# A change to a kernel

A Trainium2 kernel in raw Bass. Each change is traced through the code before it is run; then its result is given, and at the end why.

## The inputs

From the reference program:

~~~python
D_MODEL = 1024
BATCH = 1
SEQ = 512
DEPTH = 1
CTX_LEN = 256
GRID_W = 64
ROPE_THETA = 10000.0
NORM_EPS = 1e-6
Q_BLOCK = 128
A_HEADS = 4
A_HEAD_DIM = 64
A_WIDTH = A_HEADS * 2 * A_HEAD_DIM
B_HEADS = 8
B_NOPE = 64
B_ROPE = 32
B_VDIM = 64
B_Q_RANK = 256
B_KV_RANK = 128
B_WIDTH = B_HEADS * B_VDIM
MIX_WIDTH = A_WIDTH + B_WIDTH
IN_WIDTH = 3 * A_WIDTH + B_Q_RANK + B_KV_RANK + B_ROPE
SPLIT_POINTS = (A_WIDTH, 2 * A_WIDTH, 3 * A_WIDTH, 3 * A_WIDTH + B_Q_RANK,
                3 * A_WIDTH + B_Q_RANK + B_KV_RANK)
FFN_HIDDEN = -(-8 * D_MODEL // (3 * 256)) * 256
DEPTH_2 = 2
HEAD_DIM = 64
A_HEADS_2 = 8
A_KV_HEADS = 2
NB_KH_MAX = 8
NB_KW = 16
C_HEADS = 16
C_KV_HEADS = 2
C_WINDOW = 128
D_FF = 2816
CONV_W = 3
LN_EPS = 1e-5
RMS_EPS = 1e-6
NEG = -1e30
DN_ALPHA = (2 * DEPTH_2) ** 0.25
DN_BETA = (8 * DEPTH_2) ** -0.25
N_EVEN = (DEPTH_2 + 1) // 2
N_ODD = DEPTH_2 // 2
A_Q = A_HEADS_2 * HEAD_DIM
A_KV = A_KV_HEADS * HEAD_DIM
B_W = B_HEADS * HEAD_DIM
def setup_inputs(seed=0):
    out = dict(first_inputs(seed))
    for name, value in second_inputs(seed + 1).items():
        if name != "x":
            out[name + "_2"] = value
    return out
def setup_inputs(seed=0):
    import zlib
    import numpy as np
    out = dict(_drawn_inputs(seed))
    spreads = {}
    factors = {'b_ada': 4.52,
     'q_a_norm': 8.0,
     'kv_a_norm': 8.0,
     'w_q_up': 2.722,
     'diff_lambda': 4.334,
     'diff_subln': 6.333,
     'ctx_2': 5.414,
     'ada_b_2': 5.933,
     'ev_q_gain_2': 8.0,
     'ev_k_gain_2': 8.0,
     'ev_rpb_2': 8.0,
     'od_sink_2': 8.0,
     'ffn_conv_b_2': 8.0}
    for name, (base, spread) in spreads.items():
        noise = np.random.default_rng([zlib.crc32(name.encode()), seed]).standard_normal(out[name].shape)
        drawn = base * np.exp(spread * noise) if base else spread * noise
        out[name] = __import__('jax').numpy.asarray(drawn.astype(out[name].dtype))
    for name, factor in factors.items():
        out[name] = (out[name] * factor).astype(out[name].dtype)
    return out
~~~

## The kernel

This version passes the check below. Parts that the changes do not touch are left out, as marked.

~~~python
import math
from contextlib import ExitStack
import numpy as np
import concourse.bass as bass
from concourse import mybir
F32 = mybir.dt.float32
F32R = mybir.dt.float32r
ALU = mybir.AluOpType
ACT = mybir.ActivationFunctionType
AX = mybir.AxisListType
P = 128
D = 1024
# ... lines 13 to 15 left out
ALPHA = 4 ** 0.25
LAM_INIT = 0.8 - 0.6 * math.exp(0.0)
S_B = 96 ** -0.5
# ... lines 19 to 26 stand in the diff
RR = {}
_n = 0
for _name, _w in (("lam", 256), ("qg", 64), ("kg", 64), ("sink", 16)):
    RR[_name] = (_n, _n + _w)
    _n += _w
NROW = _n
KK = {}
_n = 0
for _name, _w in (("ident", 128), ("ones", 128), ("mlo", 128), ("mhi", 128), ("cos", 256), ("sin", 256),
                  ("cosb", 128), ("sinb", 128)):
    KK[_name] = (_n, _n + _w)
    _n += _w
NCON = _n
# ... lines 40 to 42 left out
    def up(self, key=0):
        self.n += self.unit
        self.at[key] = self.n
        return self.sem, self.unit
# ... lines 47 to 51 left out
    def wait_ge(self, sem, value):
        if value > self.had.get(sem.name, 0):
            self.had[sem.name] = value
            self.e.wait_ge(sem, value)
class Count:
    def wait_ge(self, *a, **k):
        return self
# ... lines 59 to 87 left out
class Kit:
    def __init__(self, nc, t, out, ctx):
# ... lines 90 to 106 left out
        self.COLS = sb("COLS", NCOL)
        self.ROWS = sb("ROWS", NROW)
        self.CON = sb("CON", NCON)
# ... lines 110 to 112 left out
        self.NLT = sb("NLT", 4)
        self.PS = ctx.enter_context(nc.psum_tensor("PS", [P, 8, 512], F32))
        self.att, self.split_att, self.ff = [], [], []
        for L in range(3):
# ... lines 117 to 137 left out
            self.ff.append(F)
        self.sigs = []
        def sig(name, unit=1):
            s = Sig(ctx.enter_context(nc.semaphore(name)), unit)
            self.sigs.append(s)
            return s
# ... lines 144 to 149 stand in the diff
        self.rope_in = sig("rope_in", 16)
        self.old_in, self.spilled, self.lg_in, self.nb_in = sigs("old_in", 6), sigs("spilled", 6), sigs("lg_in", 2), sigs("nb_in", 4)
# ... lines 152 to 161 left out
        self.pe_pt = sig("pe_pt")
        self.pe_side = sig("pe_side")
        self.pe_inv = sig("pe_inv")
        self.pe_out = sig("pe_out")
# ... lines 166 to 171 left out
        self.dv_rstd = sig("dv_rstd")
        self.dv_norm = sig("dv_norm")
# ... lines 174 to 179 left out
        self.dv_lam = sig("dv_lam")
# ... lines 181 to 189 left out
        self.dv_p = sig("dv_p")
# ... lines 191 to 209 left out
        self.ac_sq = sig("ac_sq")
# ... lines 211 to 218 left out
        self.ac_ptc = sig("ac_ptc")
        self.ac_sink = sig("ac_sink")
        self.ac_inv = sig("ac_inv")
        self.ac_out = sig("ac_out")
# ... lines 223 to 241 left out
        self.ident, self.ones = self.con("ident"), self.con("ones")
        self.bank = {}
    def cols(self, name, i=0, n=None):
        a, b = CC[name]
        return self.COLS[:, a + i:(a + i + n) if n else b]
    def rows(self, name):
        return self.ROWS[:, RR[name][0]:RR[name][1]]
    def con(self, name):
        return self.CON[:, KK[name][0]:KK[name][1]]
    def x(self, tt):
        return self.X[:, tt * 1024:(tt + 1) * 1024]
# ... lines 253 to 283 left out
        tt = WOUT_TT[L][i]
# ... lines 285 to 342 left out
    def reg(self, L, a, b, c=None):
        v = self.att[L]["REG"][:, a:b]
        return v if c is None else v.rearrange("p (c t) -> p c t", c=c)
    def small(self, kind, i, j=0, n=1):
        a = {"att": (0, 4, 16), "rms": (64, 4, 6), "ln": (88, 17, 6), "head": (190, 24, 2), "sub": (88, 48, 1),
             "b": (190, 6, 8), "lam": (250, 2, 1)}[kind]
        o = a[0] + a[1] * (i % a[2]) + j
        return self.SM[:, o:o + n]
# ... lines 351 to 370 left out
    def fed_work(self, L, f, c):
        T = len(TURNED[L][f][1]) * P
# ... lines 373 to 398 left out
    def acts(self, L, us):
        out, off = [], 0
        for _, tts in GROUPS[L]:
            T = len(tts) * P
# ... lines 403 to 417 left out
    def scores(self, name, n):
        if name == "B":
            b = 2 * (n % 2)
            return self.PS[:, b:b + 2, :].rearrange("p b n -> p (b n)")
        b, o = 3 * (n // 2 % 2), n % 2 * 768
        return self.PS[:, b:b + 3, :].rearrange("p b n -> p (b n)")[:, o:o + 768]
# ... lines 424 to 456 left out
TURNED = [[(0, LAT[:2]), (0, LAT[2:])], [(0, LAT), (1, CTX)], [(0, LAT[:2]), (0, LAT[2:])]]
# ... lines 458 to 497 left out
def sync_program(k, e, w):
    t = k.t
    free = [[] for _ in range(6)]
    ada_free = [[], []]
    count = [0]
    def load(L, slot, key, src, a, b):
        for s in free[slot]:
            w.wait_ge(*s)
        e.dma_start(k.ring(L, slot, a, b), src).then_inc(*k.ring_in[slot].up(key))
# ... lines 507 to 557 left out
    def first(h):
        kind, c0, n, _ = PROJ[0][0]
        load(0, h, (0, 0), wk(t[W_IN[0]], 4 * h, 4, c0, n), 4, n)
        free[h] = [k.dv_plo((0, 0, h, 1))]
# ... lines 562 to 571 stand in the diff
        free[2 + 2 * g] = [k.pe_proj(("qup", g, 5))]
        load(0, 3 + 2 * g, ("kvup", g), wk(t["w_kv_up"], 0, 1, 512 * g, 512), 1, 512)
        free[3 + 2 * g] = [k.pe_proj(("kvup", g, 5))]
# ... lines 575 to 594 left out
def tensor_program(k, e, w):
    PS, ident, ones = k.PS, k.ident, k.ones
    rot = {"set": list(range(8)), "n": 0}
    freed = [[] for _ in range(8)]
# ... lines 599 to 601 left out
        k.bank[key] = b
# ... lines 603 to 610 left out
    def ada(first, last):
        rows = []
        for i in range(first, last):
            layer, j, _ = ADA[i]
# ... lines 615 to 621 stand in the diff
                    w.wait_ge(*k.dv_ada((i, 7, v)))
                    for r in range(4):
                        m = e.matmul(PS[32 * r:32 * r + 32, b, 0:256], ones[:, 0:32], a[:, 256 * r:256 * r + 256], start=True, stop=True)
                    m.then_inc(*k.pe_ada_rows.up((i, v)))
                    freed[b] = [k.dv_ada_rows((i, v))]
                    rows.append((i, v, layer, j))
# ... lines 628 to 640 left out
    def ada_columns(rows):
        for i, v, layer, j in rows:
            b = take(("ada", i, v))
            w.wait_ge(*k.dv_ada_rows((i, v)))
            for h in range(2):
                m = e.transpose(PS[:, b, h * P:(h + 1) * P], k.ACC[:, v * 1024 + h * P:v * 1024 + (h + 1) * P], ident)
            m.then_inc(*k.pe_ada.up((i, v)))
            freed[b] = [k.dv_mod((layer, v, j))]
        rows.clear()
    def step(bg, n=1):
# ... lines 651 to 657 stand in the diff
                w.wait_ge(*k.x_ready(L, tt))
                m = e.transpose(PS[:, b, i * P:(i + 1) * P], k.x(tt)[:, c * P:(c + 1) * P], ident)
            m.then_inc(*k.pe_xt.up((L, vec, c)))
            freed[b] = [k.dv_ht((L, vec, c)) if c % 2 else k.ac_ht((L, vec, c))]
    def turn_ahead(L):
        vec, tts = (1, CTX) if L == 1 else (0, LAT)
# ... lines 664 to 686 left out
    def turn(L, u, kind, tt):
        base = scratch(L, u)
        if kind == "b":
            if tt >= 2:
                w.wait_ge(*k.ac_plain((L, u, "cq")))
                b = take(("cq", u))
                for i in range(2):
                    m = e.transpose(PS[:, b, i * P:(i + 1) * P], k.X[:, base + i * P:base + (i + 1) * P], ident)
                m.then_inc(*k.pe_turn.up(("cq", u)))
                freed[b] = [k.dv_turned(("cq", u))]
            w.wait_ge(*k.ac_plain((L, u, "ckv")))
            b = take(("turn", L, u))
            e.transpose(PS[:, b, 0:P], k.X[:, base + 512:base + 640], ident).then_inc(*k.pe_turn.up((L, u)))
            freed[b] = [k.dv_turned((L, u))]
            return
        w.wait_ge(*tile_done(k, L, u, kind, tt))
        b = take(("turn", L, u))
        for i in range(1 if kind == "kva" else 4):
            m = e.transpose(PS[:, b, i * P:(i + 1) * P], k.X[:, base + i * P:base + (i + 1) * P], ident)
        m.then_inc(*k.pe_turn.up((L, u)))
        freed[b] = [k.dv_turned((L, u)) if turned_by_dve(L, u) else k.ac_turned((L, u))]
# ... lines 708 to 797 left out
    class Att:
# ... lines 799 to 813 left out
        def turn(self, i, at, ready):
            T = PS[:, 4:6, :].rearrange("p b n -> p (b n)")
            Pt = k.att[0]["HT"][:, at * 768:(at + 1) * 768]
            for h, a in enumerate((0, 4)):
                w.wait_ge(*ready)
                prior = self.item.get(("turned", h))
                if prior is not None:
                    w.wait_ge(*(k.dv_ptc((self.name, prior)) if h else k.ac_ptc((self.name, prior))))
                for c in range(a, min(6, a + 4)):
                    m = e.transpose(T[:, c * P:(c + 1) * P], Pt[:, c * P:(c + 1) * P], ident)
                m.then_inc(*k.pe_pt.up((self.name, i, h)))
                self.item[("turned", h)] = i
        def out_pair(self, p, n_p, vs):
# ... lines 827 to 831 left out
            for j in range(2):
                w.wait_ge(*k.ac_ptc((self.name, 2 * p + j)))
# ... lines 834 to 839 left out
            m.then_inc(*k.pe_out.up((self.name, p)))
# ... lines 841 to 846 left out
    class PairAtt:
        def __init__(self, name, L, n_p, n_pt):
            self.name, self.n_p, self.n_pt, self.HT = name, n_p, n_pt, k.att[L]["HT"]
        def free(self, b):
            for s in freed[b]:
                w.wait_ge(*s)
        def scores(self, i):
            QT, KT = k.reg(0, 0, 2048, 4), k.reg(0, 2048, 5120, 4)
            h, c, b = i // 4, i % 4 * P, 3 * (i % 2)
            rows = [slice(64 * s, 64 * s + 64) for s in range(2)]
            for x in range(3):
                self.free(b + x)
            for j, o, n, q, kt in big_pair([QT[r, h, c:c + P] for r in rows], [[KT[r, h, :]] for r in rows]):
                if (j, o) == (1, 0):
                    w.wait_ge(*k.pe_side((self.name, i)))
                m = e.matmul(k.scores(self.name, 2 * i + j)[:, o:o + n], q, kt, start=True, stop=True)
                if (j, o) == (0, 512):
                    m.then_inc(*k.pe_side.up((self.name, i)))
# ... lines 865 to 891 stand in the diff
        N = len(items)
        def free(b):
            for s in freed[b]:
                w.wait_ge(*s)
# ... lines 896 to 913 left out
        def turn(p, u):
            unit = turned_units(items[p])[u]
            for r in range(2):
                free(5 + r)
            for i, (j, o) in enumerate(unit):
                w.wait_ge(*k.ac_exp((L, p, j)))
                for r in range(2):
                    q = slice(64 * r, 64 * r + 64)
                    m = e.transpose(PS[:, 5 + r, 64 * i:64 * i + 64], k.p_place(L, p, j)[q, o:o + P], ident[q, q])
            m.then_inc(*k.pe_pt.up((L, p, u)))
            freed[5], freed[6] = [k.ac_ptc((L, p, u))], [k.dv_ptc((L, p, u))]
# ... lines 925 to 932 left out
        def result(p):
# ... lines 934 to 937 left out
            for c in range(n):
                w.wait_ge(*k.ac_ptc((L, p, c // 4)))
# ... lines 940 to 943 left out
            m.then_inc(*k.pe_out.up((L, p)))
# ... lines 945 to 1009 left out
    def ffn(L, bg):
# ... lines 1011 to 1058 left out
        def up(pi, gi, wh, wl):
            T = len(groups[gi][1]) * P
            for j in range(2):
                b = take(("up", L, pi, gi, j))
                out = PS[:, b, 0:T] if L == 1 else PS[:, b, :].rearrange("p (f t) -> p f t", f=2)
                for c in range(8):
                    w.wait_ge(*k.dv_wlo((L, pi, c // 4)))
                    m = three(out, wh, wl, j, c, k.fed_group(L, "HH", gi, c), k.fed_group(L, "HL", gi, c))
                m.then_inc(*k.pe_up.up((L, pi, gi, j)))
            up_freed(pi, gi)
# ... lines 1069 to 1133 left out
    def rows(j):
        w.wait_ge(*k.ac_cs())
        for kk in range(8):
            w.wait_ge(*k.part_in[4 * j + kk // 2]())
# ... lines 1138 to 1140 left out
                if kk == 7:
                    m.then_inc(*k.pe_shift.up((j, h)))
            if (j, kk) == (0, 1):
# ... lines 1144 to 1150 stand in the diff
            m = e.transpose(PS[:, bs[c // 4], 2 * c:2 * c + 2], k.ACC[r, j * 1024 + c * P:j * 1024 + (c + 1) * P], ident[r, r])
        m.then_inc(*k.pe_shift.up(("columns", j)))
        for b in bs:
            freed[b] = [k.dv_mod((0, 0, j))]
    first_heads = PairAtt("A", 0, 6, 2)
    row_banks = [[take(("row", j, h)) for h in range(2)] for j in range(2)]
    for j in range(2):
        freed[row_banks[j][0]], freed[row_banks[j][1]] = [k.ac_row(j)], [k.dv_row(j)]
# ... lines 1159 to 1171 left out
    bg = ada(1, 4)
    step(bg, 8)
# ... lines 1174 to 1188 stand in the diff
    def turn_up(n):
        q = up_unit(n)[1] < 4
        w.wait_ge(*(k.pl_rope(("up", n)) if q else k.pl_kr(("up", n))))
        w.wait_ge(*(k.ac_plain(("up", n)) if q else k.dv_bank(("up", n))))
        b = take(("turn", "up", n))
# ... lines 1194 to 1197 left out
        freed[b] = [k.dv_turned(("up", n)) if n % 2 else k.ac_turned(("up", n))]
# ... lines 1199 to 1204 left out
        freed[b] = [k.ac_cat(tt)]
    w.wait_ge(*k.dv_turned((0, 11)))
    for n in range(20):
        g, i, tt = up_unit(n)
# ... lines 1209 to 1220 left out
        freed[b] = [k.ac_plain(("up", n))]
# ... lines 1222 to 1299 left out
    _, pi, kind, tt = UNITS[L][u]
# ... lines 1301 to 1358 left out
        if tt in (3, 4):
# ... lines 1360 to 1369 left out
        for tt in CTX:
# ... lines 1371 to 1392 left out
        for tt in (3, 2, 4, 5):
# ... lines 1394 to 1455 left out
    return tt in LAT[1:3]
# ... lines 1457 to 1470 left out
def vector_program(k, e, w):
    PS, X = k.PS, k.X
# ... lines 1473 to 1533 left out
    def variance(key, ss, a, inv, eps):
        e.tensor_scalar(a, ss, inv, eps, ALU.mult, ALU.add).then_inc(*k.dv_var.up(key))
    def root_inverse(key, a, r):
        w.wait_ge(*k.ac_root(key))
        e.reciprocal(r, a).then_inc(*k.dv_rstd.up(key))
# ... lines 1539 to 1583 left out
    def head_norm(L, u, src, n, gain, base, width, dst, perm):
# ... lines 1585 to 1587 left out
        w.wait_ge(*k.ac_sq(key))
# ... lines 1589 to 1593 left out
        e.tensor_tensor(heads(xg, n), heads(src, n), bc_mid(gain, n), ALU.mult).then_inc(*k.dv_bank.up(key))
        w.wait_ge(*k.dv_bank(key))
        w.wait_ge(*k.dv_rstd(key))
        if perm:
            e.tensor_tensor(dst, xg.rearrange("p (s j d) -> p s j d", s=2, j=4),
                            r.rearrange("p (s j) -> p s j", s=2).unsqueeze(3).to_broadcast([P, 2, 4, 64]),
                            ALU.mult).then_inc(*k.dv_head.up(key))
        else:
# ... lines 1602 to 1607 stand in the diff
                    m = e.tensor_scalar(k.latents()[0][:, i, (tt - 2) * P:(tt - 1) * P],
                                        k.ps(("cq", u))[:, i * P:(i + 1) * P], k.cols("qan", i, 1), None, ALU.mult)
                m.then_inc(*k.dv_turned.up(("cq", u)))
            w.wait_ge(*k.pe_turn((L, u)))
            e.tensor_scalar(k.latents()[1][:, tt * P:(tt + 1) * P], k.ps(("turn", L, u))[:, 0:P], k.cols("kvn"), None,
                            ALU.mult).then_inc(*k.dv_turned.up((L, u)))
        elif turned_by_dve(L, u):
            dst, scale = turned_to(k, L, u)
            nch = 1 if kind == "kva" else 4
            src = k.ps(("turn", L, u))[:, 0:nch * P].rearrange("p (c t) -> p c t", c=nch)
            w.wait_ge(*k.pe_turn((L, u)))
            if scale is None:
                e.tensor_copy(dst, src).then_inc(*k.dv_turned.up((L, u)))
            else:
                e.tensor_scalar(dst, src, scale, None, ALU.mult).then_inc(*k.dv_turned.up((L, u)))
    def projected(L, u, kind, tt):
# ... lines 1624 to 1630 left out
        elif kind == "b":
            i = u - 6
            if tt >= 2:
                w.wait_ge(*k.ac_sq((L, u, "cq")))
                variance((L, u, "cq"), k.small("b", i, 0), k.small("b", i, 1), 1.0 / 256, 1e-6)
                root_inverse((L, u, "cq"), k.small("b", i, 1), k.small("b", i, 2))
            w.wait_ge(*k.ac_sq((L, u, "ckv")))
# ... lines 1638 to 1670 left out
    def last_rms(tt):
        g = len(CHUNKS[0]) - 1
        rms(("fin", tt), tt, [x_added(k, 0, g, h, tt) for h in range(2)] + [k.lg_in[0](("f", 0))], k.ff[0]["LG"][:, 0:1024])
    def project(L, bg=iter(())):
        have, late, n = set(), [], 0
        if L == 0:
# ... lines 1677 to 1682 stand in the diff
            for c in range(4):
                turned_low(L, vec, c)
            split(L, 0, 1)
# ... lines 1686 to 1726 left out
    def largest(name, n, nk):
        e.tensor_reduce(k.small("att", n), k.scores(name, n)[:, 0:nk], AX.X, ALU.max, negate=True).then_inc(*k.dv_max.up((name, n)))
    def first_maxima(i):
        w.wait_ge(*k.pe_score(("A", i)))
# ... lines 1731 to 1734 left out
    def total_inverse(name, n):
        w.wait_ge(*k.ac_exp((name, n)))
        e.reciprocal(k.small("att", n, 2), k.small("att", n, 1)).then_inc(*k.dv_rstd.up((name, n)))
    def normal(name, L, n, nk, n_p):
        p = k.att[L]["HT"][:, n % n_p * 768:n % n_p * 768 + nk]
        total_inverse(name, n)
        w.wait_ge(*k.dv_rstd((name, n)))
        e.tensor_scalar(p, p, k.small("att", n, 2), None, ALU.mult).then_inc(*k.dv_p.up((name, n)))
    def mix(i):
        ta, r2, rho = k.small("att", 2 * i, 1), k.small("att", 2 * i + 1, 2), k.small("att", 2 * i + 1, 3)
        pa, pb = k.a_place(2 * i), k.a_place(2 * i + 1)
        w.wait_ge(*k.ac_exp(("A", 2 * i + 1)))
        both = k.small("att", 2 * i, 0, 8).rearrange("p (n j) -> p n j", n=2)
        e.reciprocal(both[:, :, 2], both[:, :, 1]).then_inc(*k.dv_rstd.up(("A", i)))
        w.wait_ge(*k.dv_rstd(("A", i)))
        e.tensor_scalar(rho, r2, ta, k.NLT[:, 0:1], ALU.mult, ALU.mult).then_inc(*k.dv_rstd.up(("A", i, "rho")))
        w.wait_ge(*k.dv_rstd(("A", i, "rho")))
        e.scalar_tensor_tensor(out=pa, in0=pb, scalar=rho, in1=pa, op0=ALU.mult, op1=ALU.add).then_inc(*k.dv_p.up(("A", i)))
    def pt_tail(name, L, n, nkt, n_p, n_pt):
# ... lines 1754 to 1756 left out
        w.wait_ge(*k.pe_pt((name, n, 1)))
        if n >= n_pt:
            w.wait_ge(*k.pe_out((name, (n - n_pt) // 2)))
        e.tensor_copy(k.att[L]["HT"][:, o + 512:o + nkt * P], PS[:, k.turned_banks(name) + 1, 0:nkt * P - 512]).then_inc(*k.dv_ptc.up((name, n)))
# ... lines 1761 to 1855 left out
    def rms(key, tt, ready, gain=None, src=None):
# ... lines 1857 to 1948 left out
        for i, tt in enumerate(WOUT_TT[L]):
# ... lines 1950 to 1988 left out
    def ffn(L, bg):
# ... lines 1990 to 2017 left out
        def after(tt):
            g = len(chunks) - 1
            ready = [x_added(k, L, g, h, tt) for h in range(2)]
# ... lines 2021 to 2060 left out
        def last_scaled(tt):
            key, x, lg = ("f", 2, tt), k.x(tt), k.ln_gain("f", 2)
# ... lines 2063 to 2071 left out
        for pi, q in enumerate(plan):
# ... lines 2073 to 2080 left out
            if q[0] == "up":
                i = ups.index(pi)
                for gi, (vec, tts) in enumerate(groups):
                    T = len(tts) * P
                    ps = [k.ps(("up", L, pi, gi, j)) for j in range(2)]
                    y = [F["TMP"][:, tmp_place(L, i, gi, j) * 512:tmp_place(L, i, gi, j) * 512 + T] for j in range(2)]
                    if L == 0:
# ... lines 2088 to 2092 left out
                        e.tensor_tensor(z, z, ps[1][:, 0:T], ALU.mult).then_inc(*k.dv_y.up((L, pi, gi)))
                    else:
                        z = y[1]
                        for j in range(2):
# ... lines 2097 to 2100 left out
                            e.scalar_tensor_tensor(out=y[j][:, 1:T], in0=ps[j][:, 0:T - 1], scalar=k.cols("cw", ch, 1),
                                                   in1=y[j][:, 1:T], op0=ALU.mult, op1=ALU.add).then_inc(*k.dv_conv.up((L, pi, gi, j)))
                            w.wait_ge(*k.dv_conv((L, pi, gi, j)))
                            e.scalar_tensor_tensor(out=y[j][:, 0:T - 1], in0=ps[j][:, 1:T], scalar=k.cols("cw", ch + 88, 1),
                                                   in1=y[j][:, 0:T - 1], op0=ALU.mult, op1=ALU.add).then_inc(*k.dv_y.up((L, pi, gi, j)))
# ... lines 2106 to 2164 left out
                                after(late)
                            late = tt
# ... lines 2167 to 2180 stand in the diff
        w.wait_ge(*k.pe_shift(("columns", j)))
        for v in (1, 0):
            for h in range(2):
                x = slice(4 * h, 4 * h + 4)
                m = e.scalar_tensor_tensor(out=k.mod(0, v, j)[:, x], in0=k.ps(("shift", j, h))[:, v + 8 * h:8 * h + 8:2], scalar=float(j),
                                           in1=k.cols("ba", 8 * j, 8)[:, x], op0=ALU.add, op1=ALU.add)
            m.then_inc(*k.dv_mod.up((0, v, j)))
        if j == 0:
            split(0, 0, 0)
    w.wait_ge(*k.ac_lam())
# ... lines 2191 to 2200 stand in the diff
            first_maxima(i)
        if i >= 3:
            mix(i - 1)
    e.drain().then_inc(*k.dv_end.up("A"))
    ss, sa, sr = (k.small("sub", 0, 16 * i, 16) for i in range(3))
    def cat_sum(i):
        w.wait_ge(*k.ac_sq(("cat", i)))
        e.tensor_reduce(ss[:, 4 * i:4 * i + 4], heads(k.att[0]["HT"][:, 512 * i:512 * i + 512], 4), AX.X,
                        ALU.add).then_inc(*k.dv_sum.up(("cat", i)))
    def cat_scaled(i):
        cat = heads(k.x(LAT[i])[:, 0:512], 4)
        w.wait_ge(*k.dv_rstd("cat"))
        e.tensor_tensor(cat, cat, bc_in(sr[:, 4 * i:4 * i + 4], 128), ALU.mult).then_inc(*k.dv_sub.up(("cat", LAT[i])))
    def turned_up(n):
# ... lines 2215 to 2219 left out
        src = k.ps(("turn", "up", n))[0:96, :].rearrange("p (c t) -> p c t", c=4)
        if i < 4:
            e.tensor_scalar(QB[:, :, i * P:(i + 1) * P], src, S_B, None, ALU.mult).then_inc(*k.dv_turned.up(("up", n)))
        else:
            e.tensor_copy(KB[:, :, (i - 4) * P:(i - 3) * P], src).then_inc(*k.dv_turned.up(("up", n)))
    w.wait_ge(*k.pe_end("A"))
    for n in range(20):
        g, i, tt = up_unit(n)
# ... lines 2228 to 2238 left out
            e.tensor_copy(ov[:, :, 0:64], ps[:, :, 0:64]).then_inc(*k.dv_bank.up(("up", n)))
# ... lines 2240 to 2265 left out
        for tt in ALL if L == 1 else LAT:
# ... lines 2267 to 2274 left out
def scalar_program(k, e, w):
    t, PS, X = k.t, k.PS, k.X
    def copy(dst, src, scale=None):
        if scale is None:
            return e.activation(dst, src, ACT.Copy)
        return e.activation(dst, src, ACT.Copy, scale=scale)
    def root(key, a):
        w.wait_ge(*k.dv_var(key))
        e.activation(a, a, ACT.Sqrt).then_inc(*k.ac_root.up(key))
    def rms(key, tt, square, ready, src=None):
        for s in ready:
            w.wait_ge(*s)
        e.activation(square, k.x(tt) if src is None else src, ACT.Square, accum_out=k.small("rms", tt, 0)).then_inc(*k.ac_sq.up(key))
        root(key, k.small("rms", tt, 1))
    def layer_norm(stage, L, tt):
# ... lines 2290 to 2292 left out
        e.activation(x, x, ACT.Identity, bias=k.small("ln", tt, 16), scale=k.small("ln", tt, 15)).then_inc(*k.ac_ln.up(key))
# ... lines 2294 to 2300 left out
    def turned_high(L, vec, c):
# ... lines 2302 to 2304 left out
        copy(k.ht(L)[0][:, c, off:off + n], k.turn_place(L, vec, c, n)).then_inc(*k.ac_hth.up((L, vec, c)))
# ... lines 2306 to 2317 left out
    def split(L, pi, h):
# ... lines 2319 to 2324 left out
        for i, x in enumerate((slice(0, 2 * n), slice(2 * n, 4 * n))):
            copy(hi[:, x], raw[:, x]).then_inc(*k.ac_phi.up((L, pi, h, i)))
    def turned(L, u, kind, tt):
# ... lines 2328 to 2332 left out
        copy(dst, k.ps(("turn", L, u))[:, 0:nch * P].rearrange("p (c t) -> p c t", c=nch), scale).then_inc(*k.ac_turned.up((L, u)))
    def low_rank(u, name, src, dst, j):
        key = (0, u, name)
        ss, a, r = (k.small("b", u - 6, j + i) for i in range(3))
        e.activation(dst, src, ACT.Square, accum_out=ss).then_inc(*k.ac_sq.up(key))
        root(key, a)
        w.wait_ge(*k.dv_rstd(key))
        copy(dst, src, r).then_inc(*k.ac_plain.up(key))
    def projected(L, u, kind, tt):
# ... lines 2342 to 2346 left out
        if kind == "k":
            if tt < 2:
                copy(X[:, base:base + 512], ps).then_inc(*k.ac_plain.up((L, u)))
        elif kind == "v":
            copy(value_view(k, L, kind)[:, tt, :], ps).then_inc(*k.ac_plain.up((L, u)))
        elif kind == "b":
# ... lines 2353 to 2356 left out
            if tt < 2:
                copy(k.latents()[2][:, tt, :], ps[:, 128:160]).then_inc(*k.ac_plain.up((L, u)))
        elif kind == "qa" or kind == "kva" and L == 1:
            n, width = (8, 512) if kind == "qa" else (2, 128)
            e.activation(X[:, base + 2 * width:base + 3 * width], ps[:, 0:width], ACT.Square).then_inc(*k.ac_sq.up((L, u)))
            root((L, u), k.small("head", u, 8, n))
            if kind == "kva":
                w.wait_ge(*k.dv_bank((L, u)))
                copy(value_view(k, L, kind)[:, tt, :], ps[:, 128:256]).then_inc(*k.ac_plain.up((L, u)))
        elif kind == "kva":
# ... lines 2367 to 2370 left out
            copy(value_view(k, L, kind)[:, tt, :], ps[:, 128:256]).then_inc(*k.ac_plain.up((L, u)))
        elif kind in ("kb", "qb") and u % 2 == 0:
            dst = feature_view(k, kind, *tt)
            copy(dst, ps[:, 0:dst.shape[1]], 0.125 if kind == "qb" else None).then_inc(*k.ac_plain.up((L, u)))
        elif kind == "vb" and u % 2 == 0:
            copy(value_view(k, L, kind)[:, tt, :], ps).then_inc(*k.ac_plain.up((L, u)))
    def last_sums(tt):
        rms(("fin", tt), tt, k.ff[0]["LG"][:, 1024:2048], [x_added(k, 0, len(CHUNKS[0]) - 1, h, tt) for h in range(2)])
    def project(L):
        have, late = set(), []
        if L == 0:
# ... lines 2382 to 2387 stand in the diff
            for c in range(4):
                turned_high(L, vec, c)
# ... lines 2390 to 2430 left out
    def power(name, L, n, nk, at, sign=1.0):
        w.wait_ge(*k.dv_max((name, n | 1 if name == "A" else n)))
        dst = k.a_place(n) if name == "A" else k.att[L]["HT"][:, at * 768:at * 768 + nk]
        e.activation(dst, k.scores(name, n)[:, 0:nk], ACT.Exp, bias=k.small("att", n),
                     scale=sign, accum_out=k.small("att", n, 1)).then_inc(*k.ac_exp.up((name, n)))
    def out_weights_high(L, n, h, i):
# ... lines 2437 to 2441 left out
        copy(hi[:, x, :], k.ring(L, h, 4, 512)[:, x, :]).then_inc(*k.ac_wohi.up((L, n, h, i)))
    def pairs():
        items = items_of(k, 0)
        def pt_head(n):
            o = (5 + n % 3) * 768
            w.wait_ge(*k.pe_pt(("B", n, 0)))
            if n >= 3:
                w.wait_ge(*k.pe_out(("B", (n - 3) // 2)))
            copy(k.att[0]["HT"][:, o:o + 512], PS[:, 4, 0:512]).then_inc(*k.ac_ptc.up(("B", n)))
        def result(p):
            it = items[p]
            w.wait_ge(*k.pe_out(("B", p)))
            copy(k.x(it["tt"])[:, it["col"] * P:(it["col"] + 1) * P], k.result("B", p)).then_inc(*k.ac_out.up(("B", p)))
        for p, it in enumerate(items):
            for j in range(2):
# ... lines 2457 to 2459 left out
                if n >= 5:
                    w.wait_ge(*k.pe_pt(("B", n - 5, 1)))
# ... lines 2462 to 2559 left out
    def w_out(L):
# ... lines 2561 to 2567 left out
        def high(i):
# ... lines 2569 to 2572 left out
            for h in range(2):
                x = slice(h * 512, h * 512 + 512)
                copy(xh[:, x], k.x(tt)[:, x]).then_inc(*k.ac_xh.up((L, tt, h)))
# ... lines 2576 to 2582 left out
        for i, tt in enumerate(WOUT_TT[L]):
# ... lines 2584 to 2595 left out
    def ffn(L):
        F, plan, chunks, groups = k.ff[L], PLAN[L], CHUNKS[L], GROUPS[L]
        ups = ups_of(L)
        def last_root(tt):
            key, x = ("f", 2, tt), k.x(tt)
            if by_scalar(tt):
# ... lines 2602 to 2606 left out
                e.activation(out, x, ACT.Identity, accum_out=k.small("ln", tt, 0)).then_inc(*k.ac_sum.up(key))
                w.wait_ge(*k.dv_nb(key))
                w.wait_ge(*k.ac_sum(key))
                e.activation(out, x, ACT.Square, bias=k.small("ln", tt, 12), accum_out=k.small("ln", tt, 1)).then_inc(*k.ac_sq.up(key))
# ... lines 2611 to 2613 left out
        for pi, q in enumerate(plan):
# ... lines 2615 to 2619 left out
            if q[0] == "up":
                i = ups.index(pi)
                us = chunks[q[1]]
                for gi, (vec, tts) in enumerate(groups):
                    T = len(tts) * P
                    y = [F["TMP"][:, tmp_place(L, i, gi, j) * 512:tmp_place(L, i, gi, j) * 512 + T] for j in range(2)]
                    for j in range(1 if L == 0 else 2):
                        w.wait_ge(*k.pe_up((L, pi, gi, j)))
                        w.wait_ge(*tmp_free(k, L, i, gi, j))
                        ps = k.ps(("up", L, pi, gi, j))[:, 0:T]
                        if L == 0:
                            e.activation(y[0], ps, ACT.Silu).then_inc(*k.ac_y.up((L, pi, gi)))
                        else:
                            ch = j * 22 + q[2]
                            w.wait_ge(*k.col_in())
                            e.activation(y[j], ps, ACT.Identity, bias=k.cols("cb", (L - 1) * 44 + ch, 1),
                                         scale=k.cols("cw", (L - 1) * 132 + 44 + ch, 1)).then_inc(*k.ac_y.up((L, pi, gi, j)))
# ... lines 2637 to 2648 left out
                    copy(k.acts(L, us)[gi][0][:, q[2] - us[0], :], z).then_inc(*k.ac_hi.up((L, pi, gi)))
            elif q[1] == len(chunks) - 1 and q[2] == 1:
# ... lines 2651 to 2659 left out
                            layer_norm("f", L, tt)
                        elif L == 2:
                            last_root(tt)
# ... lines 2663 to 2678 stand in the diff
    w.wait_ge(*k.dv_lam("sum"))
    e.activation(lt, lt, ACT.Exp).then_inc(*k.ac_lam.up())
    for j in range(2):
        w.wait_ge(*k.pe_shift((j, 0)))
        copy(k.ACC[0:2, j * 1024:j * 1024 + 512], k.ps(("row", j, 0))[0:2, :]).then_inc(*k.ac_row.up(j))
        if j == 0:
            split(0, 0, 0)
# ... lines 2686 to 2699 stand in the diff
        w.wait_ge(*k.dv_rstd(("A", i)))
# ... lines 2701 to 2718 stand in the diff
        e.activation(k.att[0]["HT"][:, 512 * i:512 * i + 512], k.x(tt)[:, 0:512], ACT.Square).then_inc(*k.ac_sq.up(("cat", i)))
    def turned_up(n):
# ... lines 2721 to 2725 left out
        src = k.ps(("turn", "up", n))[0:96, :].rearrange("p (c t) -> p c t", c=4)
        if i < 4:
            copy(QB[:, :, i * P:(i + 1) * P], src, S_B).then_inc(*k.ac_turned.up(("up", n)))
        else:
            copy(KB[:, :, (i - 4) * P:(i - 3) * P], src).then_inc(*k.ac_turned.up(("up", n)))
    w.wait_ge(*k.pe_end("A"))
    for n in range(20):
        g, i, tt = up_unit(n)
        _, _, VB = b_views(k, g)
# ... lines 2735 to 2738 left out
        if i < 4:
            w.wait_ge(*k.dv_rope(("up", n)))
            copy(heads(X[:, o:o + 384], 4)[:, :, 0:64], ps[:, :, 0:64]).then_inc(*k.ac_plain.up(("up", n)))
        else:
            w.wait_ge(*k.dv_bank(("up", n)))
            copy(heads(VB[:, tt, :], 4), ps[:, :, 64:128]).then_inc(*k.ac_plain.up(("up", n)))
# ... lines 2745 to 2748 left out
        if n == CAT_TURNED:
            for x in LAT:
                w.wait_ge(*k.pe_turn(("cat", x)))
                w.wait_ge(*k.dv_lam("sub"))
                copy(k.x(x)[:, 0:512], k.ps(("cat", x)), k.NLT[:, 1:2]).then_inc(*k.ac_cat.up(x))
# ... lines 2754 to 2764 left out
        for tt in ALL if L == 1 else LAT:
# ... lines 2766 to 2772 left out
def gpsimd_program(k, e, w):
# ... lines 2774 to 2858 left out
    def w_out(L, blocks):
# ... lines 2860 to 2869 left out
        for i, tt in enumerate(WOUT_TT[L]):
            if L:
                w.wait_ge(*k.spilled[tt](L) if tt in LAT or L == 1 else k.spilled[tt](1))
            src = t["x"][(tt - 2) * P:(tt - 1) * P, :] if L == 0 else t["spill"][tt]
            e.dma_start(old[i], src).then_inc(*k.old_in[tt].up(("wo", L)))
# ... lines 2875 to 2882 left out
        for tt in LAT:
            spill(tt)
    def ffn(L):
# ... lines 2886 to 2892 left out
        if L < 2:
            a, b = KK["cos"][0], KK["sin"][1]
            e.dma_start(k.CON[:, a:b], t["rope1"] if L == 0 else t["con"][:, a:b]).then_inc(*k.rope_in.up(L + 1))
# ... lines 2896 to 2922 left out
        for pi, q in enumerate(plan):
            if q[0] == "up":
                for gi, (vec, tts) in enumerate(groups if L else ()):
                    T, i = len(tts) * P, ups.index(pi)
# ... lines 2927 to 2930 left out
            else:
# ... lines 2932 to 2937 left out
                elif h == 1:
# ... lines 2939 to 2942 left out
                            if L == 2 and tt != LAT[0]:
                                output(tt - 1)
# ... lines 2945 to 2957 stand in the diff
        if i < 4:
            w.wait_ge(*k.dv_rope(("up", n)))
# ... lines 2960 to 2964 left out
            e.tensor_copy(ov[:, :, 64:96], bc_mid(KR[:, i - 4, :], 4)).then_inc(*k.pl_kr.up(("up", n)))
# ... lines 2966 to 2973 left out
        for tt in ALL if L == 1 else LAT:
# ... lines 2975 to 3010 left out
def build(nc, t, out):
    ctx = ExitStack()
# ... lines 3013 to 3034 left out
def constants():
    con = np.zeros((P, NCON), np.float32)
# ... lines 3037 to 3076 left out
def rope_by_column(con):
    a, b = KK["cos"][0], KK["sin"][1]
    v = con[:, a:b].reshape(P, 2, 4, 64).transpose(1, 2, 0, 3).reshape(2, 8, 64, 64)
    return v.transpose(0, 2, 1, 3).reshape(2, 4, P, 64).transpose(2, 0, 1, 3).reshape(P, b - a)
def kernel(**inputs):
    import concourse.bacc as bacc
    from concourse.bass_utils import run_bass_kernel_spmd as run
    a = {k: np.asarray(v) for k, v in inputs.items()}
    f = np.float32
# ... lines 3086 to 3094 stand in the diff
    evo = np.concatenate([evo[:512].reshape(2, 4, 64, D).transpose(1, 0, 2, 3).reshape(512, D), evo[512:]])
    odo = a["od_w_out_2"][0].reshape(2, 8, 64, D).transpose(1, 0, 2, 3).reshape(D, D)
    odw = a["od_w_in_2"][0]
    odq = odw[:, :1024].reshape(1024, 2, 2, 4, 64).transpose(0, 2, 1, 3, 4).reshape(1024, 1024)
# ... lines 3099 to 3117 left out
    t["spill"] = nc.dram_tensor("spill", (NT, P, D), F32, kind="Internal").ap()
# ... lines 3119 to 3122 left out
~~~

## The check

Each version is built for the chip and then run in the instruction-level simulator with its race detector on. The run must end, and the outputs must be finite and agree with the reference within bounds. A version can fail by a data race, a semaphore race, a deadlock, NaN or inf, wrong values, a read of memory that it has not written, or a refusal by the build. The simulator fills memory that was never written with NaN and refuses most reads of bytes that still belong to an earlier tile. The race detector takes semaphore waits and drains, with what follows from them, as order. Queue order serves between TensorE's matmuls and transposes, except in the row-tile case below; on another engine it does not order a compute instruction's write after an earlier compute instruction's read, whatever the distance. It also counts as data races, when nothing orders them, two engines on one PSUM bank and 32-partition quadrant, reads included; two matmuls from different row tiles of one tiling mode into one bank and quadrant; and two Pool instructions in which different Q7 cores both read or both write the same 16 partitions, the cores being counted from each operand's start partition. A wait on an engine's compute instruction covers its earlier compute instructions. Most reads of SBUF or PSUM bytes last written under another tensor's name are refused, padding included.

## Change 1, to the kernel above

~~~diff
--- before.py
+++ after.py
@@ -19,8 +19,8 @@
 LAT, CTX, ALL = (2, 3, 4, 5), (0, 1), (0, 1, 2, 3, 4, 5)
 CC = {}
 _n = 0
-for _name, _w in (("c", 8), ("cc", 8), ("c2", 8), ("cc2", 8), ("qan", 2), ("kvn", 1), ("sub", 1),
-                  ("cw", 264), ("cb", 88), ("ba", 144), ("lg", 48)):
+for _name, _w in (("c", 8), ("cc", 8), ("c2", 8), ("cc2", 8), ("ba", 144), ("qan", 2), ("kvn", 1), ("sub", 1),
+                  ("cw", 264), ("cb", 88), ("lg", 48)):
     CC[_name] = (_n, _n + _w)
     _n += _w
 NCOL = _n
@@ -144,6 +144,7 @@
         def sigs(name, n, unit=16):
             return [sig(f"{name}{i}", unit) for i in range(n)]
         self.col_in, self.con_in, self.row_in = (sig(f"{n}_in", 16) for n in ("col", "con", "row"))
+        self.cond_in, self.ident_in = (sig(f"{n}_in", 16) for n in ("cond", "ident"))
         self.x_in, self.ring_in, self.ada_in, self.gate_in = sigs("x_in", 6), sigs("ring_in", 6), sigs("ada_in", 2), sigs("gate_in", 4)
         self.row_block_in = sigs("row_block_in", 2)
         self.part_in = sigs("part_in", 8)
@@ -562,10 +563,14 @@
     free[1] = [k.pe_shift("first")]
     for j in range(2):
         for u in range(4):
-            if (j, u) == (1, 3):
+            if (j, u) == (1, 1):
                 first(0)
             e.dma_start(k.part(j, u), wk(t["w_ada"], 2 * u, 2, 1024 * j, 1024)).then_inc(*k.part_in[4 * j + u].up())
     first(1)
+    for tt in LAT:
+        e.dma_start(k.x(tt), t["x"][(tt - 2) * P:(tt - 1) * P, :]).then_inc(*k.x_in[tt].up())
+    e.dma_start(k.COLS[:, CC["ba"][1]:], t["cols"][:, CC["ba"][1]:]).then_inc(*k.col_in.up())
+    e.dma_start(k.CON[:, KK["ones"][1]:], t["con"][:, KK["ones"][1]:]).then_inc(*k.con_in.up())
     project(0)
     for g in range(2):
         load(0, 2 + 2 * g, ("qup", g), wk(t["w_q_up"], 0, 2, 384 * g, 384), 2, 384)
@@ -615,7 +620,7 @@
             ada_columns(rows)
             for _ in range(8):
                 yield
-            w.wait_ge(*k.con_in())
+            w.wait_ge(*k.ident_in())
             for v in vecs(i):
                 if j not in (2, 5):
                     b, a = take(("ada rows", i, v)), k.ACC[:, v * 1024:(v + 1) * 1024]
@@ -651,7 +656,7 @@
         for _ in range(n):
             next(bg, None)
     def turn_x(L, vec, tts, cs=range(8)):
-        w.wait_ge(*k.con_in())
+        w.wait_ge(*k.ident_in())
         for c in cs:
             b = take(("xt", L, vec, c))
             for i, tt in enumerate(tts):
@@ -865,27 +870,28 @@
             m.then_inc(*k.pe_score.up((self.name, i)))
             for x in range(3):
                 freed[b + x] = [k.ac_exp((self.name, 2 * i + j)) for j in range(2)]
-        def turn(self, i, nkt, ready):
-            T = PS[:, 6:8, :].rearrange("p b n -> p (b n)")
+        def turn(self, i, ready):
             Pt = k.a_place(2 * i)
             w.wait_ge(*ready)
-            for h, a in enumerate(range(0, nkt, 4)):
-                self.free(6 + h)
-                for c in range(a, min(nkt, a + 4)):
-                    m = e.transpose(T[:, c * P:(c + 1) * P], Pt[:, c * P:(c + 1) * P], ident)
-                freed[6 + h] = [k.ac_ptc((self.name, i))]
-            m.then_inc(*k.pe_pt.up((self.name, i, 1)))
+            self.free(6)
+            self.free(7)
+            for c in range(6):
+                for r in range(2):
+                    q = slice(64 * r, 64 * r + 64)
+                    m = e.transpose(PS[:, 6 + r, 64 * c:64 * c + 64], Pt[q, c * P:(c + 1) * P], ident[q, q])
+            m.then_inc(*k.pe_pt.up((self.name, i)))
+            freed[6] = [k.ac_ptc((self.name, i))]
+            freed[7] = [k.ac_ptc((self.name, i))]
         def turned_p(self, i):
             o = (self.n_p + i % self.n_pt) * 768
             return self.HT[:, o:o + 768]
         def out_one(self, i, v):
             pt = self.turned_p(i)
             w.wait_ge(*k.ac_ptc((self.name, i)))
-            self.free(7)
             for c in range(6):
                 m = e.matmul(k.result(self.name, i), pt[:, c * P:(c + 1) * P], v(c), start=c == 0, stop=c == 5)
             m.then_inc(*k.pe_out.up((self.name, i)))
-            freed[7] = [k.ac_out((self.name, i))]
+            freed[7].append(k.ac_out((self.name, i)))
     def full_mm(l, kt):
         return [(0, 512, l, kt[:, 0:512]), (512, 256, l, kt[:, 512:768])]
     def woven_pairs(L, items):
@@ -1144,7 +1150,7 @@
                 m.then_inc(*k.pe_shift.up("first"))
     def columns(j):
         bs = [take(("shift", j, h)) for h in range(2)]
-        w.wait_ge(*k.con_in())
+        w.wait_ge(*k.ident_in())
         for c in range(8):
             w.wait_ge(*(k.dv_row(j) if c >= 4 else k.ac_row(j)))
             r = slice(64, 66) if c >= 4 else slice(0, 2)
@@ -1174,15 +1180,13 @@
     V = k.reg(0, 5120, 8192, 6)
     def values_of(i):
         return lambda c: V[:, c, i // 4 * P:(i // 4 + 1) * P]
-    for i in range(2, 16):
-        first_heads.scores(i)
+    for i in range(2, 18):
+        if i < 16:
+            first_heads.scores(i)
+        first_heads.turn(i - 2, k.dv_p(("A", i - 2)))
         if i >= 3:
             first_heads.out_one(i - 3, values_of(i - 3))
-        first_heads.turn(i - 2, 6, k.dv_p(("A", i - 2)))
-    first_heads.out_one(13, values_of(13))
-    for i in (14, 15):
-        first_heads.turn(i, 6, k.dv_p(("A", i)))
-        first_heads.out_one(i, values_of(i))
+    first_heads.out_one(15, values_of(15))
     e.drain().then_inc(*k.pe_end.up("A"))
     rot["set"], rot["n"] = list(range(8)), 0
     CQT, CKVT, _ = k.latents()
@@ -1602,6 +1606,7 @@
             e.tensor_tensor(dst, heads(xg, n), bc_in(r, 64), ALU.mult).then_inc(*k.dv_head.up(key))
     def turned(L, u, kind, tt):
         if kind == "b":
+            w.wait_ge(*k.col_in())
             if tt >= 2:
                 w.wait_ge(*k.pe_turn(("cq", u)))
                 for i in range(2):
@@ -1677,6 +1682,13 @@
             have.add(1)
             turn_x(0, 1)
             split(0, 0, 1)
+            for tt in LAT:
+                w.wait_ge(*k.ac_sq(("x", tt)))
+                variance(("x", tt), k.small("rms", tt, 0), k.small("rms", tt, 1), 1.0 / D, 1e-6)
+            for tt in LAT:
+                root_inverse(("x", tt), k.small("rms", tt, 1), k.small("rms", tt, 2))
+                w.wait_ge(*k.dv_rstd(("x", tt)))
+                e.tensor_scalar(k.x(tt), k.x(tt), k.small("rms", tt, 2), None, ALU.mult).then_inc(*k.dv_norm.up(("x", tt)))
         else:
             vec = int(L == 1)
             have.add(vec)
@@ -2167,14 +2179,14 @@
             if not step_by_group(L, pi) and not step_ahead(L, pi):
                 step(bg, ffn_steps(L, pi))
         step(bg, 100)
-    for tt in ALL:
+    for tt in CTX:
         rms(("x", tt), tt, [])
     LT, lt, lam4 = k.reg(0, 0, 128), k.small("lam", 0, 0, 2), k.rows("lam").rearrange("p (a c b) -> p a c b", a=2, c=2)
     w.wait_ge(*k.row_in())
     e.tensor_tensor(heads(LT, 2), lam4[:, :, 0, :], lam4[:, :, 1, :], ALU.mult).then_inc(*k.dv_sum.up("lam"))
     w.wait_ge(*k.dv_sum("lam"))
     e.tensor_reduce(lt, heads(LT, 2), AX.X, ALU.add).then_inc(*k.dv_lam.up("sum"))
-    w.wait_ge(*k.col_in())
+    w.wait_ge(*k.cond_in())
     for j in range(2):
         w.wait_ge(*k.pe_shift((j, 1)))
         e.tensor_copy(k.ACC[64:66, j * 1024 + 512:j * 1024 + 1024], k.ps(("row", j, 1))[64:66, :]).then_inc(*k.dv_row.up(j))
@@ -2191,10 +2203,11 @@
     e.tensor_tensor(k.NLT[:, 0:1], lt[:, 1:2], lt[:, 0:1], ALU.subtract).then_inc(*k.dv_lam.up("diff"))
     w.wait_ge(*k.dv_lam("diff"))
     e.tensor_scalar(k.NLT[:, 0:1], k.NLT[:, 0:1], -LAM_INIT, None, ALU.add).then_inc(*k.dv_lam.up("neg"))
-    e.tensor_scalar(k.NLT[:, 1:2], k.cols("sub"), 1.0 - LAM_INIT, None, ALU.mult).then_inc(*k.dv_lam.up("sub"))
     bg = ada(1, 4)
     w.wait_ge(*k.dv_lam("neg"))
     project(0, bg)
+    w.wait_ge(*k.col_in())
+    e.tensor_scalar(k.NLT[:, 1:2], k.cols("sub"), 1.0 - LAM_INIT, None, ALU.mult).then_inc(*k.dv_lam.up("sub"))
     w.wait_ge(*k.pe_proj((0, UNITS[0][-1][0])))
     for i in range(2, 17):
         if i < 16:
@@ -2382,6 +2395,12 @@
             have.add(1)
             turn_x(0, 1)
             split(0, 0, 1)
+            for tt in LAT:
+                w.wait_ge(*k.x_in[tt]())
+                o = 1024 * (tt - 2)
+                e.activation(k.reg(0, o, o + 1024), k.x(tt), ACT.Square, accum_out=k.small("rms", tt, 0)).then_inc(*k.ac_sq.up(("x", tt)))
+            for tt in LAT:
+                root(("x", tt), k.small("rms", tt, 1))
         else:
             vec = int(L == 1)
             have.add(vec)
@@ -2663,16 +2682,14 @@
                 if L == 1:
                     for c in range(8):
                         modulated(2, 0, c)
-    e.dma_start(k.COLS[:, :], t["cols"]).then_inc(*k.col_in.up())
-    for tt in ALL:
-        if tt == 2:
-            e.dma_start(k.CON[:, :], t["con"]).then_inc(*k.con_in.up())
-        src = t["ctx"][tt * P:(tt + 1) * P, :] if tt < 2 else t["x"][(tt - 2) * P:(tt - 1) * P, :]
-        e.dma_start(k.x(tt), src).then_inc(*k.x_in[tt].up())
+    e.dma_start(k.COLS[:, 0:CC["ba"][1]], t["cols"][:, 0:CC["ba"][1]]).then_inc(*k.cond_in.up())
+    for tt in CTX:
+        e.dma_start(k.x(tt), t["ctx"][tt * P:(tt + 1) * P, :]).then_inc(*k.x_in[tt].up())
+    e.dma_start(k.CON[:, 0:KK["ones"][1]], t["con"][:, 0:KK["ones"][1]]).then_inc(*k.ident_in.up())
     e.dma_start(k.ROWS[:, :], t["rows"].to_broadcast([P, NROW])).then_inc(*k.row_in.up())
-    w.wait_ge(*k.col_in())
+    w.wait_ge(*k.cond_in())
     e.activation(k.CS[:, :], k.cols("c", 0, 32), ACT.Silu).then_inc(*k.ac_cs.up())
-    for tt in ALL:
+    for tt in CTX:
         o = 1024 * (1 + tt % 2)
         rms(("x", tt), tt, k.reg(0, o, o + 1024), [k.x_in[tt]()])
     lt = k.small("lam", 0, 0, 2)
@@ -2686,14 +2703,15 @@
     project(0)
     def a_turned(i):
         o = (6 + i % 2) * 768
-        w.wait_ge(*k.pe_pt(("A", i, 1)))
-        if i >= 2:
-            w.wait_ge(*k.pe_out(("A", i - 2)))
-        copy(k.att[0]["HT"][:, o:o + 768], PS[:, 6:8, :].rearrange("p b n -> p (b n)")[:, 0:768]).then_inc(*k.ac_ptc.up(("A", i)))
+        w.wait_ge(*k.pe_pt(("A", i)))
+        if i >= 1:
+            w.wait_ge(*k.pe_out(("A", i - 1)))
+        copy(k.att[0]["HT"][:, o:o + 768].rearrange("p (c r q) -> p r c q", c=6, r=2),
+             PS[:, 6:8, 0:384].rearrange("p r (c q) -> p r c q", c=6)).then_inc(*k.ac_ptc.up(("A", i)))
     def a_power(n):
         i = n // 2
         if i >= 5:
-            w.wait_ge(*(k.dv_p(("A", i - 3)) if n % 2 else k.pe_pt(("A", i - 3, 1))))
+            w.wait_ge(*(k.dv_p(("A", i - 3)) if n % 2 else k.pe_pt(("A", i - 3))))
         power("A", 0, n, 768, n % 6)
     def a_result(i):
         w.wait_ge(*k.pe_out(("A", i)))
@@ -2701,18 +2719,14 @@
         copy(k.x(LAT[i % 4])[:, i // 4 * P:(i // 4 + 1) * P], k.result("A", i),
              k.small("att", 2 * i, 2)).then_inc(*k.ac_out.up(("A", i)))
     w.wait_ge(*k.pe_proj((0, UNITS[0][-1][0])))
-    for i in range(3, 16):
+    for i in range(3, 19):
         a_turned(i - 3)
-        a_power(2 * i - 2)
-        a_power(2 * i - 1)
-        a_result(i - 3)
-    a_turned(13)
-    a_power(30)
-    a_result(13)
-    a_power(31)
-    for i in (14, 15):
-        a_turned(i)
-        a_result(i)
+        if i >= 4:
+            a_result(i - 4)
+        if i < 17:
+            a_power(2 * i - 2)
+            a_power(2 * i - 1)
+    a_result(15)
     e.drain().then_inc(*k.ac_end.up("A"))
     for i, tt in enumerate(LAT):
         w.wait_ge(*k.ac_out(("A", 12 + i)))
@@ -2945,13 +2959,14 @@
                     if L == 2:
                         output(LAT[-1])
     blocks = row_blocks(1, 4)
+    w.wait_ge(*k.part_in[7]())
     project(0, blocks)
     gate_bias(0, 2, 0, [])
     gate_bias(0, 5, 0, [])
     KR = k.latents()[2]
     w.wait_ge(*k.pl_kr((0, 11)))
     w.wait_ge(*k.ac_plain((0, 7)))
-    w.wait_ge(*k.pe_pt(("A", 0, 1)))
+    w.wait_ge(*k.pe_pt(("A", 0)))
     for n in range(20):
         o, i = n % 3 * 640, up_unit(n)[1]
         ov = heads(X[:, o:o + 384], 4)
@@ -3086,9 +3101,9 @@
     def colv(v):
         return v.reshape(-1, P).T
     cols = np.concatenate(
-        [colv(a["c"][0]), colv(a["c_ctx"]), colv(a["c_2"][0]), colv(a["c_ctx_2"]), colv(a["q_a_norm"][0]),
-         colv(a["kv_a_norm"][0]), colv(a["diff_subln"][0]), colv(a["ffn_conv_w_2"].reshape(-1)),
-         colv(a["ffn_conv_b_2"].reshape(-1)), colv(a["b_ada"][0]), colv(a["ada_b_2"].reshape(-1))]
+        [colv(a["c"][0]), colv(a["c_ctx"]), colv(a["c_2"][0]), colv(a["c_ctx_2"]), colv(a["b_ada"][0]),
+         colv(a["ada_b_2"].reshape(-1)), colv(a["q_a_norm"][0]), colv(a["kv_a_norm"][0]), colv(a["diff_subln"][0]),
+         colv(a["ffn_conv_w_2"].reshape(-1)), colv(a["ffn_conv_b_2"].reshape(-1))]
         + [colv(a[n].reshape(4, D)[i]) for i in range(3) for n in ("ln_g_2", "ln_b_2")], axis=1)
     rows = np.concatenate([a["diff_lambda"].reshape(-1), a["ev_q_gain_2"][0], a["ev_k_gain_2"][0], a["od_sink_2"][0]])
     evo = a["ev_w_out_2"][0]
~~~

### Trace

1. Hunks in order.
- CC puts "ba" (144) before "qan"; `CC["ba"]` becomes columns 32 to 176.
- New semaphores `cond_in`, `ident_in`.
- Sync queue: `first(0)` moves to (1, 1); then four LAT `x` loads, the COLS tail from 176 and the CON tail from 256.
- PE: three `con_in` waits become `ident_in`.
- `PairAtt.turn`: 12 transposes of 64 rows, r=0 into bank 6 and r=1 into bank 7, columns 0:384. `out_one` loses `self.free(7)`, and its assignment becomes an append.
- PE head loop runs 2..17, turn before out, with `out_one(15)` after it.
- DVE: `col_in` wait in `turned`; LAT variance, root and scaling inside `project`; start-up rms only for CTX; `cond_in` wait; NLT column 1 after `project`.
- ACT: LAT squares into REG 0:4096; split loads; `a_turned` reads two banks, with `pe_out(i-1)` in place of `pe_out(i-2)`; loop 3..18, then `a_result(15)`.
- Pool: `part_in[7]` wait, `pe_pt(("A", 0))`.
- Host: `cols` reordered.

2. Do the host columns match CC? The host gives 32 condition columns, `b_ada` and `ada_b_2`, then qan, kvn, sub, cw, cb and lg. CC lists the same order. The head DMA covers 0:176 and the tail 176 onward, so each column is written once. This agrees.

3. Are the moved columns read after they land? `cols("c", 0, 32)` and `cols("ba", 8 * j, 8)` lie below 176, and both readers wait `cond_in`. `qan` and `kvn` are read in DVE `turned` behind `w.wait_ge(*k.col_in())`. `sub` is read after a `col_in` wait following `project(0, bg)`. The FFN has its own `col_in` wait on ACT. The readers of the CON tail (rope) and their waits are left out.

4. Is ident complete? CON 0:256 holds ident and ones under `ident_in`, and the printed transposes and the ones-matmul wait on it.

5. LAT normalisation: ACT waits `x_in[tt]`, squares, increments `ac_sq`; DVE waits that, makes the variance; ACT takes the root; DVE waits it inside `root_inverse`, then waits `dv_rstd` and scales in place. Does the REG scratch collide with LT at REG 0:128? DVE reads LT in the reduce that signals `dv_lam("sum")`, and ACT waited for that before the lambda Exp. That collision is closed. All four squares precede the four roots on ACT and DVE takes them in the same order, so there is no circular wait.

6. New transposes: input is 64 partitions by 128 columns, output 128 partitions by 64 columns. r=0 and r=1 are different row tiles but go to banks 6 and 7, so the two row tiles never share a bank. Each bank takes 6*64 = 384 fp32 columns, 1536 bytes of 2 KiB. In `a_turned` the output view is (r, c, q) with destination c*128 + r*64 + q; the source PS[:, 6+r, 64c+q] matches. The column position of `k.result("A", i)` in bank 7 is left out, so overlap with 256:384 cannot be decided.

7. First trips. PE i=2: scores(2), turn(0). i=3: scores(3), turn(1), out_one(0). ACT i=3: a_turned(0), powers 4 and 5. i=4: a_turned(1), which waits `pe_pt(1)` and `pe_out(0)`, then a_result(0). turn(1) waits ac_ptc(0), which ACT gives without needing anything from turn(1). No cycle.

8. Middle trip: can out_one(5) write bank 7 while a_turned(6) reads it? PE issues turn(6), then out_one(5), which waits only ac_ptc(5). ACT's a_turned(6) first waits `pe_out(("A", 5))`, so the read follows the matmuls. Closed by that new `i - 1`.

9. Middle trip, other direction: is result 4 read before out_one(5) overwrites it? turn(5) set `freed[7]` to [ac_ptc(5)] and out_one(4) appended ac_out(4). turn(6) calls `self.free(7)` and so waits ac_out(4), then out_one(5) follows on PE. Here the order is carried by the turn issued between two outs.

10. Last trips. PE i=17: no scores; turn(15) waits ac_ptc(14) and ac_out(13); out_one(14) waits ac_ptc(14), writes result 14, and appends ac_out(14). The loop ends and `out_one(15, ...)` follows with no turn(16). Its only wait is `w.wait_ge(*k.ac_ptc((self.name, 15)))`; the appended ac_out(14) is never consumed before these matmuls.

11. Where does ACT stand? At i=18 it runs a_turned(15), which increments ac_ptc(15), and only then `a_result(14)`, which reads `k.result("A", 14)`. A wait on ac_ptc(15) covers earlier ACT compute instructions, not the later a_result(14). That read waits pe_out(14) and a reciprocal, and nothing makes it wait or signal before out_one(15). So six TensorE matmuls write bank 7 on all quadrants while ScalarE may read bank 7. The PSUM page of the Trainium skill counts a TensorE write and a ScalarE read on one bank and quadrant as a collision even at other columns, so alternating result columns would not help. The bank is named by `freed[7].append(k.ac_out(...))`. The removed `self.free(7)` was the wait that went away.

12. Could the final drain or `pe_end` order it? Both come after out_one(15). `ac_end` comes after a_result(15). Neither lies between the pair.

13. Remaining: `a_power(n)` for pair i≥5 waits `pe_pt(i-3)` for the even place, so the three-pair rotation stays guarded. The HT target of a_turned(i), slot 6 + i % 2, was last read by out_one(i-2), covered by pe_out(i-1). The Pool key ("A", 0) is incremented by the new turn.

14. Ranking: the unordered pair out_one(15) against a_result(14) exists on every schedule, since both are released after a_turned(15). The undecided result columns in bank 7 could alter values, but nothing printed shows it. The forecast is a data race at the tail of the head loop.

Verdict before the run: it fails with a data race (chance of passing: 6 in 100).

### Result

The version failed with a data race.

~~~text
PsumBankConflict: PSUM bank conflict (core 0): PE WRITE(PS) and the earlier Activation READ(PS) both use PSUM bank 7, partitions 0-31, and nothing orders them: the earlier instruction is Activation instruction #173 and engine PE is only synchronized with Activation instructions through #172.
Prior Instruction I-2167 : ACT Activation wait:S[dv_rstd]>=45 out=[dt.float32@X_set+4480:[[6144, 128], [1, 128]]] in=[dt.float32@PS_set+3968:[[4096, 128], [1, 128]], 0, dt.float32@SM_set+50:[[256, 128], [1, 1]], 0] func=ActivationFunctionType.Copy  update:S[ac_out]++1
Current Instruction I-11502 :  PE Matmult wait:S[ac_ptc]>=16 out=[dt.float32@PS_set+3968:[[4096, 128], [1, 128]]] in=[dt.float32@REG0_set+5504:[[15616, 128], [1, 128]], dt.float32@HT0_set+5376:[[6144, 128], [1, 128]]] start_tensor_calc=True stop_tensor_calc=False tile_size=(128, 128) tile_position=(0, 0) 
~~~

## Trying a fix

Step 11 found this. The prior Activation read, with SM column 50, is `a_result(14)`; the PE matmul waiting `ac_ptc` >= 16 opens `out_one(15)`. PE is synchronized through Activation #172, the read is #173. PE must wait `ac_out` of pair 14 before the last product.

~~~diff
--- before.py
+++ after.py
@@ -1187,4 +1187,5 @@
         if i >= 3:
             first_heads.out_one(i - 3, values_of(i - 3))
+    first_heads.free(7)
     first_heads.out_one(15, values_of(15))
     e.drain().then_inc(*k.pe_end.up("A"))
~~~

At this point `freed[7]` holds `ac_ptc` of 15 and `ac_out` of 14, so the read precedes the matmuls. ACT reaches both needing only `pe_pt` of 15, `pe_out` of 14 and the DVE reciprocal, so no cycle forms. Restoring the wait inside `out_one` would deadlock, since `a_turned(i)` now waits `pe_out` of i - 1. Earlier pairs ran clean; the risk left is an unseen fault after the head loop. Chance of passing: 84 in 100.

The patched version passed the check.

The pass confirms that the wait orders ScalarE's read of result 14 before the last product; the patched version was not run on a chip. It cures the fault without excess order: `freed[7]` also holds `ac_ptc` of 15, which `out_one(15)` awaits anyway. It gives up only the overlap of that product with `a_result(14)`. A direct wait on `ac_out` of pair 14 in the same place would serve too.

## Why change 1 failed

A wait on an engine's compute instruction covers that instruction and its earlier compute instructions, never a later one, so the copy's signal says nothing of the read issued behind it. Before the change, `turn(15)` stood between the last two outs and its own free waited for `ac_out(14)`. The PSUM page makes a TensorE write against a ScalarE read in one bank and quadrant a hardware error with wrong data. A chip is therefore exposed, by overwriting result 14 as well (not run).

The trace in hindsight. The forecast was right, and step 11 decided it, after step 10 showed that the appended `ac_out(14)` is "never consumed". The last sentence of step 11 names the wrong wait: in the old order the `self.free(7)` in `out_one(15)` came after `turn(15)` had reset `freed[7]`, so it waited only for `ac_ptc` of 15, and the wait for `ac_out(14)` was lost when `turn(15)` moved ahead of `out_one(14)`. Step 6 left the place of `k.result("A", i)` open. The message settles it for 14 and 15: columns 384:512 of bank 7, clear of the transposes' 0:384, and the same place for both, so the case is stronger than the bank rule alone. Step 3 rested on left-out lines for the rope readers. The patched version's pass shows that the check finds no other fault there, including in the parts that steps 2 to 9 closed.

To carry over. When a reordered software pipeline drops a consumer's own bank wait because a neighbouring step waits for it, check the last trip, where that neighbour no longer runs, and compare the awaited semaphore's place in the other engine's new order.
